# A change to a kernel

A Trainium2 kernel in Tile. Each change is traced through the code before it is run; then its result is given, and at the end why.

## The inputs

From the reference program:

~~~python
D_MODEL = 1024
BATCH = 1
SEQ = 1024
DEPTH = 1
ML_H = 4
ML_HD = D_MODEL // 8
ML_W = ML_H * ML_HD
ML_CONV = 4
ML_CHUNK = 64
ATT_H = 8
ATT_KV = 2
ATT_HD = 64
ATT_W = ATT_H * ATT_HD
WINDOW = 128
ATT_BLOCK = WINDOW
ROPE_THETA = 10000.0
MIX_W = ML_W + ATT_W
IN_COLS = 4 * ML_W + 2 * ML_H + ATT_W + 2 * ATT_KV * ATT_HD
D_FF = 2816
FFN_CONV = 3
N_MOD = 6
RMS_EPS = 1e-6
kernel_name = "hybrid_mlstm_swa_convffn_layer"
_drawn_inputs = setup_inputs
def setup_inputs(seed: int = 0) -> dict:
    key = jax.random.key(seed)
    ks = jax.random.split(key, 24)
    f32 = jnp.float32
    nrm = lambda k, shp, s: jax.random.normal(k, shp, f32) * s
    gain = lambda k, shp: 1.0 + 0.05 * jax.random.normal(k, shp, f32)
    L = DEPTH
    f_bias = jnp.linspace(3.0, 6.0, ML_H, dtype=f32)[None, :] + nrm(ks[7], (L, ML_H), 0.1)
    return {
        "x": nrm(ks[0], (BATCH, SEQ, D_MODEL), 1.0),
        "c": nrm(ks[1], (BATCH, D_MODEL), 1.0),
        "w_ada": nrm(ks[2], (L, D_MODEL, N_MOD * D_MODEL), 0.5 * D_MODEL ** -0.5),
        "b_ada": nrm(ks[3], (L, N_MOD * D_MODEL), 0.02),
        "pre_mix_g": gain(ks[4], (L, D_MODEL)),
        "w_in": nrm(ks[5], (L, D_MODEL, IN_COLS), D_MODEL ** -0.5),
        "ml_conv_w": nrm(ks[6], (L, ML_CONV, 2 * ML_W), ML_CONV ** -0.5),
        "ml_conv_b": nrm(ks[8], (L, 2 * ML_W), 0.02),
        "ml_i_b": nrm(ks[9], (L, ML_H), 0.1),
        "ml_f_b": f_bias,
        "ml_norm_g": gain(ks[10], (L, ML_H, ML_HD)),
        "attn_sinks": nrm(ks[11], (L, ATT_H), 1.0),
        "attn_norm_g": gain(ks[12], (L, ATT_W)),
        "w_out": nrm(ks[13], (L, MIX_W, D_MODEL), MIX_W ** -0.5),
        "post_mix_g": gain(ks[14], (L, D_MODEL)),
        "pre_ffn_g": gain(ks[15], (L, D_MODEL)),
        "w_up": nrm(ks[16], (L, D_MODEL, 2 * D_FF), D_MODEL ** -0.5),
        "ffn_conv_w": nrm(ks[17], (L, FFN_CONV, 2 * D_FF), FFN_CONV ** -0.5),
        "ffn_conv_b": nrm(ks[18], (L, 2 * D_FF), 0.02),
        "w_down": nrm(ks[19], (L, D_FF, D_MODEL), D_FF ** -0.5),
        "post_ffn_g": gain(ks[20], (L, D_MODEL)),
    }
def setup_inputs(seed=0):
    import zlib
    import numpy as np
    out = dict(_drawn_inputs(seed))
    spreads = {}
    factors = {'pre_mix_g': 3.941,
     'ml_conv_b': 64.0,
     'ml_i_b': 200.0,
     'ml_norm_g': 7.908,
     'attn_sinks': 22.9,
     'attn_norm_g': 4.366,
     'post_mix_g': 4.058,
     'pre_ffn_g': 2.942,
     'ffn_conv_b': 7.449,
     'post_ffn_g': 4.208}
    for name, (base, spread) in spreads.items():
        noise = np.random.default_rng([zlib.crc32(name.encode()), seed]).standard_normal(out[name].shape)
        drawn = base * np.exp(spread * noise) if base else spread * noise
        out[name] = __import__('jax').numpy.asarray(drawn.astype(out[name].dtype))
    for name, factor in factors.items():
        out[name] = (out[name] * factor).astype(out[name].dtype)
    return out
~~~

## The kernel

This version passes the check below. Parts that the changes do not touch are left out, as marked.

~~~python
import math
from contextlib import ExitStack
import numpy as np
import concourse.bass as bass
import concourse.tile as tile
from concourse import mybir
from concourse._compat import with_exitstack
F32 = mybir.dt.float32
F32R = mybir.dt.float32r
AF = mybir.ActivationFunctionType
ALU = mybir.AluOpType
AX = mybir.AxisListType
PSUM = bass.MemoryType.PSUM
DRAM = bass.MemoryType.DRAM
P = 128
D = 1024
S = 1024
NB = S // P
KD = D // P
ML_H = 4
HD = 128
ATT_H = 8
DFF = 2816
NFF = DFF // P
EPS = 1e-6
NEG = -1e30
C_BADA = 0
C_PREMIX = C_BADA + 48
C_PREFFN = C_PREMIX + 8
C_POSTMIX = C_PREFFN + 8
C_POSTFFN = C_POSTMIX + 8
C_MIXG = C_POSTFFN + 8
C_MLCW = C_MIXG + 8
C_MLCB = C_MLCW + 32
C_FCW = C_MLCB + 8
C_FCB = C_FCW + 3 * 2 * NFF
NCOL = C_FCB + 2 * NFF
K_ID = 0
K_COS = K_ID + 128
K_SIN = K_COS + 256
NCONST = K_SIN + 256
VG = 264
VW = HD + 2
ATT0 = ML_H * VW
MIXC = ATT0 + 512
# ... lines 46 to 62 left out
):
    nc = tc.nc
    V, A, G, T = nc.vector, nc.scalar, nc.gpsimd, nc.tensor
    def f(ap):
        return ap.bitcast(F32)
    def bc(ap, axis, shape):
        return ap.unsqueeze(axis).to_broadcast(shape)
    def split(hi, lo, src, eng=V):
        A.copy(hi, src)
        eng.tensor_tensor(lo, src, f(hi), op=ALU.subtract)
    def mm3(ps, lh, ll, rh, rl, first, last):
        T.matmul(ps, lh, rh, start=first, stop=False)
        T.matmul(ps, lh, rl, start=False, stop=False)
        T.matmul(ps, ll, rh, start=False, stop=last)
    def rstd_of(dst, ssq, n):
        G.tensor_scalar(dst, ssq, 1.0 / n, EPS, op0=ALU.mult, op1=ALU.add)
        G.tensor_tensor(dst, dst, neghalf[:, : dst.shape[1]], op=ALU.pow)
    cp = ctx.enter_context(tc.tile_pool(name="const", bufs=1))
    drp = ctx.enter_context(tc.tile_pool(name="scratch", bufs=1, space=DRAM))
    ident = cp.tile([P, P], F32, name="ident")
    cv = cp.tile([P, NCOL], F32, name="cv")
    rw = cp.tile([P, 16], F32, name="rw")
    ones = cp.tile([P, P], F32, name="ones")
    neghalf = cp.tile([P, 8], F32, name="neghalf")
    mod = cp.tile([P, 48], F32, name="mod")
    gains = cp.tile([P, 4, 8], F32, name="gains")
    nsink = cp.tile([P, 8], F32, name="nsink")
    g_mix, g_ffn, p_mix, p_ffn = (gains[:, i, :] for i in range(4))
    g_dram = drp.tile([2, D], F32, name="g_dram")
    u_dram = drp.tile([32, P], F32, name="u_dram")
    x1_dram = drp.tile([S, D], F32, name="x1_dram")
    hp = ctx.enter_context(tc.tile_pool(name="hT", bufs=1))
    mixp = ctx.enter_context(tc.tile_pool(name="mix", bufs=1))
    wp = ctx.enter_context(tc.tile_pool(name="w", bufs=1))
    px = ctx.enter_context(tc.tile_pool(name="psum_x", bufs=1, space=PSUM))
    adap = tc.alloc_tile_pool(name="ada", bufs=1, side="right")
    py = tc.alloc_tile_pool(name="psum_y", bufs=1, space=PSUM)
    mm = lambda name: px.tile([P, 512], F32, tag="mm", bufs=2, name=name)
    pB = lambda name: px.tile([P, 512], F32, tag="B", bufs=2, name=name)
    pA = lambda name: py.tile([P, 512], F32, tag="A", bufs=2, name=name)
    pC = lambda name: py.tile([P, 512], F32, tag="C", bufs=2, name=name)
    def block_tile(b, name):
        return mixp.tile([P, MIXC], F32, tag=f"mix{b}", name=name)
    def transposed_pair(i, name):
        return tuple(hp.tile([P, KD, 512], F32R, tag=f"{part}{i}", name=f"{name}{part}{i}") for part in ("hi", "lo"))
    def w_raw(name):
        return wp.tile([P, 4 * VG], F32, tag="raw", bufs=3, name=name)
    def w_pair(name):
        return tuple(wp.tile([P, 4 * VG], F32R, tag=part, bufs=3, name=f"{name}{part}") for part in ("hi", "lo"))
    def w_unit(src, w, name, engs=(V,), dst=None):
        raw = w_raw(f"{name}raw")
        nc.sync.dma_start(raw[:, :w], src)
        hi, lo = (dst or w_pair)(name)
        n = w // len(engs)
        for i, eng in enumerate(engs):
            s = slice(i * n, (i + 1) * n)
            split(hi[:, s], lo[:, s], raw[:, s], eng)
        return hi, lo
    cb = adap.tile([P, D], F32, name="cb")
    kp = tc.alloc_tile_pool(name="keys", bufs=1, side="right")
    khi = kp.tile([P, 2, S], F32R, name="khi")
    klo = kp.tile([P, 2, S], F32R, name="klo")
    G.memset(f(khi), 0.0)
    G.memset(f(klo), 0.0)
    ap0 = tc.alloc_tile_pool(name="start", bufs=1, side="right")
    xT = ap0.tile([P, KD, S], F32, name="xT")
    crow, cth = (ap0.tile([P, D], F32, tag=f"w{i}", name=n)[0:1, :] for i, n in enumerate(("crow", "cth")))
    nc.scalar.dma_start(crow, c)
    half = cp.tile([1, P], F32, name="half")
# ... lines 132 to 134 left out
    A.activation(cth, crow, AF.Tanh, scale=0.5)
    V.scalar_tensor_tensor(crow, cth, 1.0, crow, op0=ALU.add, op1=ALU.mult)
    for h in range(2):
        ps = mm(f"cb{h}")
        T.matmul(ps, half, crow[:, 512 * h : 512 * (h + 1)], start=True, stop=True)
        A.copy(cb[:, 512 * h : 512 * (h + 1)], ps)
    def ada_chunk(j, w, pool):
        nc.sync.dma_start(w, w_ada[j * P : (j + 1) * P, :])
        if pool:
            G.tensor_tensor(w, w, cb, op=ALU.mult)
            A.activation(w, w, AF.Copy, accum_out=mod[:, j : j + 1])
        else:
            V.scalar_tensor_tensor(w, w, 1.0, cb, op0=ALU.mult, op1=ALU.mult, accum_out=mod[:, j : j + 1])
    def mod_shift(part, k0, k1):
        s = slice(8 * part + k0, 8 * part + k1)
        V.tensor_tensor(mod[:, s], mod[:, s], cv[:, C_BADA + 8 * part + k0 : C_BADA + 8 * part + k1], op=ALU.add)
    def mod_gain(dst, part, base, k0, k1, plus):
        mod_shift(part, k0, k1)
        V.scalar_tensor_tensor(
            dst[:, k0:k1], mod[:, 8 * part + k0 : 8 * part + k1], plus,
            cv[:, base + k0 : base + k1], op0=ALU.add, op1=ALU.mult,
        )
    units = []
    NU = 22
    def ensure(n):
        while len(units) < min(n, NU):
            u = len(units)
            if u in (2, 3):
                units.append(w_unit(w_vg[u - 2], 4 * VG, f"w{u}"))
            else:
                units.append(w_unit(w_in[u if u < 2 else u - 2], 1024, f"w{u}", (G if u >= 10 else V,)))
    hT = [transposed_pair(i, "hT") for i in range(2)]
    ssq = cp.tile([P, NB], F32, name="ssq")
    rst = cp.tile([P, NB], F32, name="rst")
# ... lines 169 to 188 left out
    gb = cp.tile([P, KD], F32, name="gb")
    V.scalar_tensor_tensor(gb, cv[:, C_BADA + 8 : C_BADA + 16], 1.0, cv[:, C_PREMIX : C_PREMIX + 8], op0=ALU.add, op1=ALU.mult)
    def ada_tile(i, j):
        i = i if i < 10 else (i - 10) ^ 1
        if i < 2:
            return ap0.tile([P, D], F32, tag=f"w{i}", name=f"ada{j}")
        return block_tile(i - 2, f"ada{j}")[:, :D]
# ... lines 196 to 211 left out
    def ada_bg(n):
        for _ in range(n):
            j = ada_left.pop(0)
            ada_chunk(j, lp.tile([P, D], F32, tag="w", bufs=3, name=f"ada{j}"), False)
    def token_group(u, n, evac):
        (h0, l0), (h1, l1) = units[u], units[u + 1]
        uh = [h0[:, : 4 * n].rearrange("p (k n) -> p k n", k=4), h1[:, : 4 * n].rearrange("p (k n) -> p k n", k=4)]
        ul = [l0[:, : 4 * n].rearrange("p (k n) -> p k n", k=4), l1[:, : 4 * n].rearrange("p (k n) -> p k n", k=4)]
        for b in range(NB):
            hi, lo = hT[b // 4]
            ts = slice((b % 4) * P, (b % 4 + 1) * P)
            ps = mm(f"tg{u}_{b}")
            for k in range(KD):
                mm3(ps[:, :n], hi[:, k, ts], lo[:, k, ts], uh[k // 4][:, k % 4, :], ul[k // 4][:, k % 4, :], k == 0, k == KD - 1)
            evac(b, ps)
# ... lines 227 to 236 left out
    mix = [block_tile(b, f"mix{b}") for b in range(NB)]
    vscale = 0.25 / math.sqrt(HD)
    def mix_v(b):
        return mix[b][:, :ATT0].rearrange("p (h v) -> p h v", h=ML_H)
    def mix_chunk(b, k):
        return mix_v(b)[:, k, :HD] if k < ML_H else mix[b][:, ATT0 + (k - ML_H) * P : ATT0 + (k - ML_H + 1) * P]
    ap_ = tc.alloc_tile_pool(name="att", bufs=1, side="right")
    vat = ap_.tile([P, NB, P], F32, name="vat")
    trig = ap_.tile([P, 2, NB, 32], F32, name="trig")
    nc.scalar.dma_start(trig.rearrange("p t b f -> p (t b f)"), consts[:, K_COS:])
    cos, sin = trig[:, 0], trig[:, 1]
    gates = cp.tile([P, 64], F32, name="gates")
    def rope(dst, src, b, nh):
        cb_ = cos[:, b, :].unsqueeze(1).unsqueeze(1).to_broadcast([P, nh, 2, 32])
        sb_ = sin[:, b, :].unsqueeze(1).to_broadcast([P, nh, 32])
        ta = ap_.tile([P, 256], F32, tag="ra", bufs=2, name=f"ra{b}_{nh}")
        tb = ap_.tile([P, 256], F32, tag="rb", bufs=2, name=f"rb{b}_{nh}")
        ta = ta[:, : nh * 64].rearrange("p (h t f) -> p h t f", h=nh, t=2)
        tb = tb[:, : nh * 64].rearrange("p (h t f) -> p h t f", h=nh, t=2)
        V.tensor_tensor(ta, src, cb_, op=ALU.mult)
        V.tensor_tensor(tb[:, :, 0, :], src[:, :, 1, :], sb_, op=ALU.mult)
        V.tensor_tensor(tb[:, :, 1, :], src[:, :, 0, :], sb_, op=ALU.mult)
        G.tensor_tensor(dst[:, :, 0, :], ta[:, :, 0, :], tb[:, :, 0, :], op=ALU.subtract)
        G.tensor_tensor(dst[:, :, 1, :], ta[:, :, 1, :], tb[:, :, 1, :], op=ALU.add)
    def kv_evac(b, ps):
        kr = ap_.tile([P, 256], F32, tag="qr", bufs=2, name=f"kr{b}")
        rope(kr[:, :P].rearrange("p (h t f) -> p h t f", h=2, t=2),
             ps[:, :P].rearrange("p (h t f) -> p h t f", h=2, t=2), b, 2)
        A.copy(vat[:, b, :], ps[:, P : 2 * P])
        pk = pB(f"pk{b}")
        T.transpose(pk[:, :P], kr[:, :P], ident)
        ts = slice(b * P, (b + 1) * P)
        for g in range(2):
            r = slice(64 * g, 64 * g + 64)
            A.copy(khi[r, g, ts], pk[r, :P])
            V.tensor_tensor(klo[r, g, ts], pk[r, :P], f(khi[r, g, ts]), op=ALU.subtract)
    masks = ap_.tile([P, 2, P], F32, name="masks")
# ... lines 274 to 276 left out
    rsta = cp.tile([P, NB], F32, name="rsta")
    def att_front(gi, b, ps):
        qr = ap_.tile([P, 256], F32, tag="qr", bufs=2, name=f"qr{gi}_{b}")
# ... lines 280 to 284 left out
        qhi = ap_.tile([P, 256], F32R, tag="qhi", bufs=2, name=f"qhi{gi}_{b}")
        qlo = ap_.tile([P, 256], F32R, tag="qlo", bufs=2, name=f"qlo{gi}_{b}")
        A.activation(qhi, pq[:, :256], AF.Copy, scale=0.125)
        V.scalar_tensor_tensor(qlo, pq[:, :256], 0.125, f(qhi), op0=ALU.mult, op1=ALU.subtract)
        den = ap_.tile([P, 4], F32, tag="den", bufs=3, name=f"den{gi}_{b}")
        ngm = ap_.tile([P, 4], F32, tag="ngm", bufs=3, name=f"ngm{gi}_{b}")
        mx = ap_.tile([P, 4], F32, tag="mx", bufs=3, name=f"mx{gi}_{b}")
        es = ap_.tile([P, 4], F32, tag="es", bufs=3, name=f"es{gi}_{b}")
        sinks = rw[:, 8:16].rearrange("p (v j) -> p j v", v=2)[:, 2 * gi : 2 * gi + 2, :]
        nsk = nsink.rearrange("p (v j) -> p j v", v=2)[:, 2 * gi : 2 * gi + 2, :]
        sm = ap_.tile([P, 4, P], F32, tag="sm", bufs=3, name=f"sm{gi}_{b}")
        kn = P if b == 0 else 2 * P
        ks = slice((b + 1) * P - kn, (b + 1) * P)
        for i in range(2):
# ... lines 299 to 304 left out
            else:
                raw = ap_.tile([P, 2, 2 * P], F32, tag="sr", bufs=3, name=f"sr{gi}_{b}_{i}")
# ... lines 307 to 311 left out
        V.tensor_reduce(mx, sm, axis=AX.X, op=ALU.max)
# ... lines 313 to 317 left out
        V.tensor_tensor(den, den, es, op=ALU.add)
        V.reciprocal(den, den)
        return sm, den
    def att_back(gi, b, sm, den):
# ... lines 322 to 325 left out
        for m in range(2) if b else (1,):
            pT = ap_.tile([P, 4, P], F32, tag="pT", bufs=4, name=f"pT{gi}_{b}_{m}")
# ... lines 328 to 344 left out
        if gi == 1:
            sq = ap_.tile([P, 4, P], F32, tag="sm", bufs=3, name=f"asq{b}")
# ... lines 347 to 352 left out
    def v_group(u, p):
        def ev(b, ps):
            A.activation(mix_v(b)[:, 2 * p : 2 * p + 2, :HD], ps[:, :256].rearrange("p (h v) -> p h v", h=2), AF.Copy, scale=vscale)
            if p == 0:
                V.tensor_tensor(gates.rearrange("p (g b) -> p g b", g=8)[:, :, b], ps[:, 256:264], rw[:, 0:8], op=ALU.add)
            else:
                ada_bg(2)
        token_group(u, VG if p == 0 else 256, ev)
# ... lines 361 to 364 left out
    def att_group(u, gi):
        pending = []
        def ev(b, ps):
            pending.append((gi, b, *att_front(gi, b, ps)))
            if len(pending) > 1:
                att_back(*pending.pop(0))
        token_group(u, 256, ev)
        att_back(*pending.pop(0))
# ... lines 373 to 377 left out
    tA = gp.tile([P, 32], F32, name="lgA")
    tB = gp.tile([P, 32], F32, name="lgB")
    tC = gp.tile([P, 32], F32, name="lgC")
    V.scalar_tensor_tensor(tA, gf_, -1.0, gf_, op0=ALU.mult, op1=ALU.min)
    A.activation(tA, tA, AF.Exp)
    V.tensor_scalar(tB, tA, 2.0, None, op0=ALU.add)
    V.reciprocal(tB, tB)
    V.tensor_tensor(tA, tA, tB, op=ALU.mult)
    V.tensor_tensor(tB, tA, tA, op=ALU.mult)
# ... lines 387 to 389 left out
    V.scalar_tensor_tensor(tC, tC, 1.0, tA, op0=ALU.add, op1=ALU.mult)
    V.tensor_scalar(tA, gf_, 0.0, None, op0=ALU.min)
# ... lines 392 to 395 left out
    R = 32
    irow = gp.tile([R, P], F32, name="irow")
    brow = gp.tile([R, P], F32, name="brow")
    arow = gp.tile([R, P], F32, name="arow")
    crow = gp.tile([R, P], F32, name="crow")
    urow = gp.tile([R, P], F32, name="urow")
# ... lines 402 to 404 left out
    V.tensor_tensor(arow, irow, brow, op=ALU.subtract)
    V.tensor_tensor_scan(crow, arow, arow, NEG, op0=ALU.max, op1=ALU.max)
    t1 = gp.tile([R, R], F32, name="gt1")
    t2 = gp.tile([R, R], F32, name="gt2")
    t3 = gp.tile([R, R], F32, name="gt3")
    mrow = gp.tile([R, R], F32, name="mrow")
    mcol = gp.tile([R, R], F32, name="mcol")
# ... lines 412 to 426 left out
    V.tensor_tensor(brow, urow, brow, op=ALU.subtract)
# ... lines 428 to 430 left out
    A.activation(wrow, arow, AF.Exp, bias=urow[:, P - 1 : P])
# ... lines 432 to 435 left out
    gcol = cp.tile([P, 5, 32], F32, name="gcol")
# ... lines 437 to 446 left out
    lp = tc.alloc_tile_pool(name="ml", bufs=1, side="right")
    ensure(10)
    v_group(8, 1)
    def conv_chunk(u, ch, name):
        hi, lo = units[u]
        hi = hi[:, :1024].rearrange("p (k n) -> p k n", k=8)
        lo = lo[:, :1024].rearrange("p (k n) -> p k n", k=8)
        ub = (wp if name[0] == "q" else lp).tile([P, 4 + S], F32, tag="ub", bufs=1, name=f"ub{name}")
# ... lines 455 to 460 left out
        y = lp.tile([P, S], F32, tag="cy", bufs=1, name=f"cy{name}")
        z = lp.tile([P, S], F32, tag=f"z{name[0]}", bufs=2, name=f"z{name}")
# ... lines 463 to 466 left out
        A.activation(z, y, AF.Tanh, scale=0.5)
        V.scalar_tensor_tensor(z, z, 1.0, y, op0=ALU.add, op1=ALU.mult)
        return z
    def ml_head(h, q, k):
        ub = lp.tile([P, NB, P], F32, tag="U", bufs=1, name=f"U{h}")
# ... lines 472 to 475 left out
        sums = lp.tile([P, 8], F32, tag="sums", bufs=2, name=f"sums{h}")
        den = lp.tile([P, 8], F32, tag="mden", bufs=2, name=f"mden{h}")
        tmp = lp.tile([P, 8], F32, tag="mtmp", bufs=2, name=f"mtmp{h}")
        Cst = None
        for g in range(2):
            cs = slice(8 * h + 4 * g, 8 * h + 4 * g + 4)
            us = ub[:, 4 * g : 4 * g + 4, :]
            dm = lp.tile([P, 4, P], F32, tag="dm", bufs=2, name=f"dm{h}_{g}")
# ... lines 484 to 486 left out
            qw = lp.tile([P, 4, P], F32, tag="qw", bufs=2, name=f"qw{h}_{g}")
# ... lines 488 to 496 left out
            sq = lp.tile([P, 4, P], F32, tag="sq", bufs=2, name=f"sq{h}_{g}")
            V.tensor_tensor(sq, pS.rearrange("p (a b) -> p a b", a=4), dm, op=ALU.mult)
            kw = lp.tile([P, 4, P], F32, tag="kw", bufs=2, name=f"kw{h}_{g}")
            V.tensor_tensor(kw, pK.rearrange("p (a b) -> p a b", a=4), bc(ws_c[:, cs], 2, [P, 4, P]), op=ALU.mult)
            for i in range(4):
# ... lines 502 to 507 left out
                if b < NB - 1:
                    st = pB(f"st{h}_{b}")
                    T.matmul(st[:, : HD + 1], kw[:, i, :], v, start=True, stop=True)
                    Cn = lp.tile([P, 130], F32, tag="C", bufs=3, name=f"C{h}_{b}")
# ... lines 512 to 518 left out
                jk = lp.tile([P, P], F32, tag="jk", bufs=1, name=f"jk{h}_{b}")
# ... lines 520 to 531 left out
    def o_group(u, p):
        def ev(b, ps):
            g3 = ps[:, :256].rearrange("p (h v) -> p h v", h=2)
            A.activation(g3, g3, AF.Tanh, scale=0.5)
            ms = mix_v(b)[:, 2 * p : 2 * p + 2, :HD]
            V.scalar_tensor_tensor(ms, g3, 1.0, ms, op0=ALU.add, op1=ALU.mult)
        token_group(u, 256, ev)
# ... lines 539 to 552 left out
    op = tc.alloc_tile_pool(name="wout", bufs=1, side="right")
# ... lines 554 to 559 left out
    prow = op.tile([8, 2, P], F32, name="prow")
# ... lines 561 to 565 left out
    def row_broadcast(i, name):
        t = wp.tile([P, 4 + S], F32, tag="ub", name=name)[:, :D]
        nc.sync.dma_start(t, g_dram[i : i + 1, :].to_broadcast([P, D]))
        return t
# ... lines 570 to 574 left out
    for k in range(KD):
        raw = w_raw(f"woraw{k}")
        nc.sync.dma_start(raw[:, :D], w_out[k * P : (k + 1) * P, :])
        wo.append([op.tile([P, D], F32R, name=f"wo{part}{k}") for part in ("hi", "lo")])
        split(*wo[k], raw[:, :D], G if k % 2 == 0 else V)
    o_group(u + 2, 1)
    h2T = [transposed_pair(i, "h2T") for i in range(2)]
    py = tc.alloc_tile_pool(name="psum_z", bufs=1, space=PSUM)
    ssb = cp.tile([P, 2, NB], F32, name="ssb")
    rsb = cp.tile([P, 2, NB], F32, name="rsb")
    def mix_t(b):
        mhi, mlo = (t[:, :D].rearrange("p (a b) -> p a b", a=KD) for t in w_pair(f"mt{b}"))
        for h in range(2):
            ps = pB(f"mtp{b}_{h}")
            for i in range(4):
                k = 4 * h + i
                T.transpose(ps[:, i * P : (i + 1) * P], mix_chunk(b, k), ident)
            for i in range(4):
                k = 4 * h + i
                gc = cv[:, C_MIXG + k : C_MIXG + k + 1]
                A.activation(mhi[:, k, :], ps[:, i * P : (i + 1) * P], AF.Copy, scale=gc)
                V.scalar_tensor_tensor(mlo[:, k, :], ps[:, i * P : (i + 1) * P], gc, f(mhi[:, k, :]), op0=ALU.mult, op1=ALU.subtract)
        return mhi, mlo
    rounds = [(2 * r, 2 * r + 1) for r in range(NFF // 2 - 2)] + [tuple(range(NFF - 4, NFF))]
    order = []
    for r, js in enumerate(rounds):
        order += [("u", j) for j in js]
        if r > 0:
            at = len(order) - (len(js) - 2)
            order.insert(at, ("d", r - 1))
    order.append(("d", len(rounds) - 1))
    flat = []
    for kind, j in order:
        flat += [2 * j, 2 * j + 1] if kind == "u" else [("d", i) for i in rounds[j]]
    got = {}
    def extra(name):
        return tuple(fp.tile([P, D], F32R, tag=f"x{part}", bufs=2, name=f"{name}{part}") for part in ("hi", "lo"))
    def fensure(n):
        while len(got) < min(n, len(flat)):
            u = flat[len(got)]
            if isinstance(u, tuple):
                got[u] = w_unit(w_down[u[1] * P : (u[1] + 1) * P, :], D, f"fd{u[1]}", dst=extra if u[1] >= NFF - 2 else None)
            else:
                got[u] = w_unit(w_up[u], D, f"fu{u}")
    def funit(u):
        fensure(flat.index(u) + 2)
        return got[u]
    mts = [mix_t(0)]
    for b in range(NB):
# ... lines 624 to 626 left out
        if b == NB - 2:
            fensure(1)
        xb = w_raw(f"xr{b}")[:, :D]
        nc.sync.dma_start(xb, x[b * P : (b + 1) * P, :])
        y = py.tile([P, D], F32, tag="u", bufs=2, name=f"y{b}")
        for h in range(2):
            for k in range(KD):
                cs = slice(512 * h, 512 * (h + 1))
                mm3(y[:, cs], mhi[:, k, :], mlo[:, k, :], wo[k][0][:, cs], wo[k][1][:, cs], k == 0, k == KD - 1)
        t = block_tile(b, f"t{b}")[:, :D]
        A.activation(t, y, AF.Square, accum_out=ssb[:, 0, b : b + 1])
# ... lines 638 to 640 left out
        V.tensor_tensor(xb, xb, t, op=ALU.add)
        nc.scalar.dma_start(x1_dram[b * P : (b + 1) * P, :], xb)
        t = block_tile(b, f"tq{b}")[:, :D]
        A.activation(t, xb, AF.Square, accum_out=ssb[:, 1, b : b + 1])
        rstd_of(rsb[:, 1, b : b + 1], ssb[:, 1, b : b + 1], D)
        t = block_tile(b, f"tn{b}")[:, :D]
        A.activation(t, xb, AF.Copy, scale=rsb[:, 1, b : b + 1])
        hi, lo = h2T[b // 4]
        ts = slice((b % 4) * P, (b % 4 + 1) * P)
        for h in range(2):
# ... lines 651 to 654 left out
            for i in range(4):
                k = 4 * h + i
                e, src = th[:, i * P : (i + 1) * P], ps[:, i * P : (i + 1) * P]
# ... lines 658 to 661 left out
            split(hi[:, 4 * h : 4 * h + 4, ts], lo[:, 4 * h : 4 * h + 4, ts], th.rearrange("p (a b) -> p a b", a=4))
    op.release()
    fp = tc.alloc_tile_pool(name="ffn", bufs=1, side="right")
    acc = [block_tile(b, f"acc{b}")[:, :D] for b in range(NB)]
    aT = {}
    def conv3(pss, ch, t):
        w = lambda i: cv[:, C_FCW + 3 * ch + i : C_FCW + 3 * ch + i + 1]
        n = S // len(pss)
        for i, ps in enumerate(pss):
            A.activation(t[:, n * i : n * (i + 1)], ps, AF.Identity, bias=cv[:, C_FCB + ch : C_FCB + ch + 1], scale=w(2))
        for tap in (1, 0):
            sh = 2 - tap
            for i, ps in enumerate(pss):
                end = min(n * (i + 1) + sh, S)
                to = t[:, n * i + sh : end]
                V.scalar_tensor_tensor(to, ps[:, : end - n * i - sh], w(tap), to, op0=ALU.mult, op1=ALU.add)
    def up(j):
        tt = []
        for v in range(2):
            hi, lo = (t[:, :D].rearrange("p (k n) -> p k n", k=KD) for t in funit(2 * j + v))
            if (j, v) == (1, 0):
                pss = [pB(f"u{j}_{v}_{t}") for t in range(2)]
                banks = pss
            else:
                pss = [py.tile([P, S], F32, tag="u", bufs=2, name=f"u{j}_{v}")]
                banks = [pss[0][:, :512], pss[0][:, 512:]]
            for t in range(2):
                for k in range(KD):
                    mm3(banks[t], hi[:, k, :], lo[:, k, :], h2T[t][0][:, k, :], h2T[t][1][:, k, :], k == 0, k == KD - 1)
            tv = fp.tile([P, S], F32, tag=f"t{v}", bufs=2, name=f"t{j}_{v}")
            conv3(pss, v * NFF + j, tv)
            tt.append(tv)
        A.activation(tt[0], tt[0], AF.Gelu_apprx_tanh)
        V.tensor_tensor(tt[0], tt[0], tt[1], op=ALU.mult)
        ahi = fp.tile([P, S], F32R, tag="ahi", bufs=4, name=f"ahi{j}")
        alo = fp.tile([P, S], F32R, tag="alo", bufs=4, name=f"alo{j}")
        split(ahi, alo, tt[0])
        aT[j] = (ahi, alo)
    g2b = row_broadcast(1, "g2b")
    halves = [slice(512 * h, 512 * (h + 1)) for h in range(2)]
    def down(r):
        dw = [funit(("d", j)) for j in rounds[r]]
        last = r == len(rounds) - 1
        if last:
            x1s = []
            for b in range(NB):
                tag = ("t0", "t1")[b // 2 % 2]
                x1s.append(fp.tile([P, D], F32, tag=tag, bufs=2, name=f"x1_{b}"))
                nc.sync.dma_start(x1s[b], x1_dram[b * P : (b + 1) * P, :])
            junk, yg = (hp.tile([P, KD, 512], F32, tag=tag, name=tag) for tag in ("hi0", "lo0"))
        for b in range(NB):
            ts = slice(b * P, (b + 1) * P)
            for h, cs in enumerate(halves):
                ps = (mm if h == 0 else pB)(f"d{r}_{b}_{h}")
                for k, j in enumerate(rounds[r]):
                    ah, al = aT[j]
                    mm3(ps, ah[:, ts], al[:, ts], dw[k][0][:, cs], dw[k][1][:, cs], k == 0, k == len(dw) - 1)
                if r == 0:
                    A.copy(acc[b][:, cs], ps)
                else:
                    V.tensor_tensor(acc[b][:, cs], acc[b][:, cs], ps, op=ALU.add)
                if last:
                    A.activation(junk[:, 2 * (b % 4) + h, :], acc[b][:, cs], AF.Square, accum_out=ssb[:, h, b : b + 1])
                    V.tensor_tensor(yg[:, 2 * (b % 4) + h, :], acc[b][:, cs], g2b[:, cs], op=ALU.mult)
            if last:
                s2, rs = ssb[:, :, b], rsb[:, 0, b : b + 1]
                G.tensor_scalar(rs, s2[:, 0:1], 1.0 / D, EPS, op0=ALU.mult, op1=ALU.add)
                G.tensor_scalar(rs, s2[:, 1:2], 1.0 / D, rs, op0=ALU.mult, op1=ALU.add)
                G.tensor_tensor(rs, rs, neghalf[:, 0:1], op=ALU.pow)
                for h, cs in enumerate(halves):
                    V.scalar_tensor_tensor(acc[b][:, cs], yg[:, 2 * (b % 4) + h, :], rs, x1s[b][:, cs], op0=ALU.mult, op1=ALU.add)
                    (nc.sync if cs.start == 0 else nc.scalar).dma_start(out[ts, cs], acc[b][:, cs])
    for kind, j in order:
        if kind == "d":
            down(j)
        else:
            up(j)
    fp.release()
    py.release()
def _constants():
    k = np.zeros((P, NCONST), np.float32)
    k[:, K_ID : K_ID + P] = np.eye(P, dtype=np.float32)
    half = 32
    inv = (10000.0 ** (-np.arange(half) / half)).astype(np.float32)
    ang = np.arange(S, dtype=np.float32)[:, None] * inv[None, :]
    for base, fn in ((K_COS, np.cos), (K_SIN, np.sin)):
        t = fn(ang.astype(np.float64)).astype(np.float32).reshape(NB, P, half)
        k[:, base : base + NB * half] = t.transpose(1, 0, 2).reshape(P, NB * half)
    return k
def _columns(v):
    return v.reshape(-1, P).T
# ... lines 753 to 768 left out
    w_up = g["w_up"][0].reshape(KD, P, 2, NFF, P).transpose(3, 2, 1, 0, 4).reshape(2 * NFF, P, D)
    cv = np.concatenate(
        [
            _columns(g["b_ada"][0]),
            _columns(g["pre_mix_g"][0]),
            _columns(g["pre_ffn_g"][0]),
            _columns(g["post_mix_g"][0]),
# ... lines 776 to 799 left out
def kernel(**inputs):
# ... lines 801 to 804 left out
    for name, a in _layout(inputs).items():
        a = np.ascontiguousarray(a)
        arrays[f"in_{name}_dram"] = a
        args.append(nc.dram_tensor(f"in_{name}_dram", a.shape, mybir.dt.from_np(a.dtype), kind="ExternalInput").ap())
    args.append(nc.dram_tensor("out_dram", (S, D), F32, kind="ExternalOutput").ap())
# ... lines 810 to 814 left out
~~~

## The check

Each version is built for the chip and then run in the instruction-level simulator with its race detector on. The run must end, and the outputs must be finite and agree with the reference within bounds. A version can fail by a data race, a semaphore race, a deadlock, NaN or inf, wrong values, a read of memory that it has not written, or a refusal by the build. The simulator fills memory that was never written with NaN and refuses most reads of bytes that still belong to an earlier tile. Tile gives a tile its slot at its first write; tiles of one tag take their slots in the order in which the code first writes them, while other ready work may be reordered; a deadlock over slots is found when the kernel is built.

## Change 1, to the kernel above

~~~diff
--- before.py
+++ after.py
@@ -578,10 +578,15 @@
         wo.append([op.tile([P, D], F32R, name=f"wo{part}{k}") for part in ("hi", "lo")])
         split(*wo[k], raw[:, :D], G if k % 2 == 0 else V)
     o_group(u + 2, 1)
-    h2T = [transposed_pair(i, "h2T") for i in range(2)]
     py = tc.alloc_tile_pool(name="psum_z", bufs=1, space=PSUM)
+    pU = lambda name: py.tile([P, D], F32, tag="u", bufs=2, name=name)
+    halves = [slice(512 * h, 512 * (h + 1)) for h in range(2)]
     ssb = cp.tile([P, 2, NB], F32, name="ssb")
     rsb = cp.tile([P, 2, NB], F32, name="rsb")
+    def pair_tile(pool, tag, name):
+        return pool.tile([P, 2, 4, 512], F32R, tag=tag, name=name)
+    A11, A12 = pair_tile(hp, "hi0", "A11"), pair_tile(hp, "lo0", "A12")
+    F = [hp.tile([P, KD, 512], F32, tag=tag, name=f"F{i}") for i, tag in enumerate(("hi1", "lo1"))]
     def mix_t(b):
         mhi, mlo = (t[:, :D].rearrange("p (a b) -> p a b", a=KD) for t in w_pair(f"mt{b}"))
         for h in range(2):
@@ -595,43 +600,70 @@
                 A.activation(mhi[:, k, :], ps[:, i * P : (i + 1) * P], AF.Copy, scale=gc)
                 V.scalar_tensor_tensor(mlo[:, k, :], ps[:, i * P : (i + 1) * P], gc, f(mhi[:, k, :]), op0=ALU.mult, op1=ALU.subtract)
         return mhi, mlo
-    rounds = [(2 * r, 2 * r + 1) for r in range(NFF // 2 - 2)] + [tuple(range(NFF - 4, NFF))]
-    order = []
-    for r, js in enumerate(rounds):
-        order += [("u", j) for j in js]
-        if r > 0:
-            at = len(order) - (len(js) - 2)
-            order.insert(at, ("d", r - 1))
-    order.append(("d", len(rounds) - 1))
-    flat = []
-    for kind, j in order:
-        flat += [2 * j, 2 * j + 1] if kind == "u" else [("d", i) for i in rounds[j]]
-    got = {}
-    def extra(name):
-        return tuple(fp.tile([P, D], F32R, tag=f"x{part}", bufs=2, name=f"{name}{part}") for part in ("hi", "lo"))
+    EARLY = 3
+    flat = [(j, i) for j in range(EARLY) for i in (1, 2)]
+    for j in range(NFF):
+        flat += [(j, i) for i in ((1, 2, 6, 5, 7, 3, 4) if j >= EARLY else (6, 5, 7, 3, 4))]
+    raws, tees, wq = {}, {}, {}
+    wslots = {}
+    def w_slot(n, name):
+        if n < 6:
+            tag = ("hi", "lo")[n % 2]
+        elif n < 6 + 5:
+            tag = "hi"
+        else:
+            i = (n - 11) % 7
+            if i in (1, 3, 5, 6):
+                if "l" not in wslots:
+                    wslots["l"] = hp.tile([P, 4, 2, 512], F32R, tag="lo1", name="wl")
+                return wslots["l"][:, (1, 3, 5, 6).index(i)]
+            tag = "hi"
+        return wp.tile([P, 4 * VG], F32R, tag=tag, bufs=3, name=name)[:, :D].rearrange("p (a b) -> p a b", a=2)
+    def up_raw(j, v):
+        if (j, v) not in raws:
+            raws[j, v] = w_raw(f"fu{j}_{v}")[:, :D]
+            nc.sync.dma_start(raws[j, v], w_up[2 * j + v])
+        return raws[j, v]
+    def up_tees(j):
+        if j not in tees:
+            g, v = up_raw(j, 0), up_raw(j, 1)
+            t12, t34 = (mixp.tile([P, MIXC], F32, tag=f"mix{3 + i}", name=f"T{j}_{i}") for i in range(2))
+            t = [t12[:, :512], t12[:, 512:D], t34[:, :512], t34[:, 512:D]]
+            b11, b21, b12, b22 = g[:, :512], g[:, 512:], v[:, :512], v[:, 512:]
+            V.tensor_tensor(t[0], b12, b11, op=ALU.subtract)
+            V.tensor_tensor(t[1], b22, t[0], op=ALU.subtract)
+            V.tensor_tensor(t[2], b22, b12, op=ALU.subtract)
+            V.tensor_tensor(t[3], b21, t[1], op=ALU.subtract)
+            tees[j] = t
+        return tees[j]
     def fensure(n):
-        while len(got) < min(n, len(flat)):
-            u = flat[len(got)]
-            if isinstance(u, tuple):
-                got[u] = w_unit(w_down[u[1] * P : (u[1] + 1) * P, :], D, f"fd{u[1]}", dst=extra if u[1] >= NFF - 2 else None)
-            else:
-                got[u] = w_unit(w_up[u], D, f"fu{u}")
-    def funit(u):
-        fensure(flat.index(u) + 2)
-        return got[u]
+        for at in range(len(wq), min(n, len(flat))):
+            j, i = flat[at]
+            src = {
+                1: lambda: up_raw(j, 0)[:, :512],
+                2: lambda: up_raw(j, 0)[:, 512:],
+                3: lambda: up_raw(j, 1)[:, 512:],
+                4: lambda: up_tees(j)[3],
+                5: lambda: up_tees(j)[0],
+                6: lambda: up_tees(j)[1],
+                7: lambda: up_tees(j)[2],
+            }[i]()
+            w = w_slot(at, f"w{j}_{i}")
+            split(w[:, 0], w[:, 1], src)
+            wq[j, i] = w
     mts = [mix_t(0)]
     for b in range(NB):
         if b + 1 < NB:
             mts.append(mix_t(b + 1))
         mhi, mlo = mts[b]
         if b == NB - 2:
-            fensure(1)
+            up_tees(0)
+            fensure(2)
         xb = w_raw(f"xr{b}")[:, :D]
         nc.sync.dma_start(xb, x[b * P : (b + 1) * P, :])
-        y = py.tile([P, D], F32, tag="u", bufs=2, name=f"y{b}")
-        for h in range(2):
+        y = pU(f"y{b}")
+        for cs in halves:
             for k in range(KD):
-                cs = slice(512 * h, 512 * (h + 1))
                 mm3(y[:, cs], mhi[:, k, :], mlo[:, k, :], wo[k][0][:, cs], wo[k][1][:, cs], k == 0, k == KD - 1)
         t = block_tile(b, f"t{b}")[:, :D]
         A.activation(t, y, AF.Square, accum_out=ssb[:, 0, b : b + 1])
@@ -645,7 +677,6 @@
         rstd_of(rsb[:, 1, b : b + 1], ssb[:, 1, b : b + 1], D)
         t = block_tile(b, f"tn{b}")[:, :D]
         A.activation(t, xb, AF.Copy, scale=rsb[:, 1, b : b + 1])
-        hi, lo = h2T[b // 4]
         ts = slice((b % 4) * P, (b % 4 + 1) * P)
         for h in range(2):
             ps = mm(f"ht{b}_{h}")
@@ -654,89 +685,255 @@
                 T.transpose(ps[:, i * P : (i + 1) * P], th[:, i * P : (i + 1) * P], ident)
             for i in range(4):
                 k = 4 * h + i
-                e, src = th[:, i * P : (i + 1) * P], ps[:, i * P : (i + 1) * P]
+                e, src = F[b // 4][:, k, ts], ps[:, i * P : (i + 1) * P]
                 if h == 0:
                     V.tensor_scalar(e, src, g_ffn[:, k : k + 1], mod[:, 24 + k : 25 + k], op0=ALU.mult, op1=ALU.add)
                 else:
                     A.activation(e, src, AF.Identity, bias=mod[:, 24 + k : 25 + k], scale=g_ffn[:, k : k + 1])
-            split(hi[:, 4 * h : 4 * h + 4, ts], lo[:, 4 * h : 4 * h + 4, ts], th.rearrange("p (a b) -> p a b", a=4))
+            if b < 4:
+                a = (A11, A12)[h]
+                split(a[:, 0, :, ts], a[:, 1, :, ts], F[0][:, 4 * h : 4 * h + 4, ts])
     op.release()
-    fp = tc.alloc_tile_pool(name="ffn", bufs=1, side="right")
-    acc = [block_tile(b, f"acc{b}")[:, :D] for b in range(NB)]
-    aT = {}
-    def conv3(pss, ch, t):
+    sp = tc.alloc_tile_pool(name="sums", bufs=1, side="right")
+    S1, S2, S3, S4 = (pair_tile(sp, f"S{i}", f"S{i}") for i in (1, 2, 3, 4))
+    def half_tiles(tag, name):
+        t = mixp.tile([P, MIXC], F32, tag=tag, name=name)
+        return t[:, :512], t[:, 512:D]
+    for b in range(4):
+        ts = slice(b * P, (b + 1) * P)
+        f11, f12, f21, f22 = F[0][:, :4, ts], F[0][:, 4:, ts], F[1][:, :4, ts], F[1][:, 4:, ts]
+        s1, s2, s3, s4 = (t.rearrange("p (a b) -> p a b", a=4) for i in (1, 2) for t in half_tiles(f"mix{i}", f"s{i}_{b}"))
+        V.tensor_tensor(s1, f21, f22, op=ALU.add)
+        V.tensor_tensor(s2, s1, f11, op=ALU.subtract)
+        V.tensor_tensor(s3, f11, f21, op=ALU.subtract)
+        V.tensor_tensor(s4, f12, s2, op=ALU.subtract)
+        for s, dst in ((s2, S2), (s1, S1), (s3, S3), (s4, S4)):
+            split(dst[:, 0, :, ts], dst[:, 1, :, ts], s)
+    A22 = pair_tile(hp, "hi1", "A22")
+    for k in range(4):
+        split(A22[:, 0, k, :], A22[:, 1, k, :], F[1][:, 4 + k, :])
+    left = {1: A11, 2: A12, 3: S4, 4: A22, 5: S1, 6: S2, 7: S3}
+    def up_product(ps, j, i, first, last):
+        fensure(flat.index((j, i)) + 6)
+        w, a = wq[j, i], left[i]
+        for k in range(4):
+            ks = slice(k * P, (k + 1) * P)
+            st, en = first and k == 0, last and k == 3
+            T.matmul(ps, w[:, 0, ks], a[:, 0, k, :], start=st, stop=False, skip_group_check=True)
+            T.matmul(ps, w[:, 0, ks], a[:, 1, k, :], start=False, stop=False, skip_group_check=True)
+            T.matmul(ps, w[:, 1, ks], a[:, 0, k, :], start=False, stop=en, skip_group_check=True)
+    def conv3(src, ch, t):
         w = lambda i: cv[:, C_FCW + 3 * ch + i : C_FCW + 3 * ch + i + 1]
-        n = S // len(pss)
-        for i, ps in enumerate(pss):
-            A.activation(t[:, n * i : n * (i + 1)], ps, AF.Identity, bias=cv[:, C_FCB + ch : C_FCB + ch + 1], scale=w(2))
+        A.activation(t, src, AF.Identity, bias=cv[:, C_FCB + ch : C_FCB + ch + 1], scale=w(2))
         for tap in (1, 0):
             sh = 2 - tap
-            for i, ps in enumerate(pss):
-                end = min(n * (i + 1) + sh, S)
-                to = t[:, n * i + sh : end]
-                V.scalar_tensor_tensor(to, ps[:, : end - n * i - sh], w(tap), to, op0=ALU.mult, op1=ALU.add)
+            V.scalar_tensor_tensor(t[:, sh:], src[:, : S - sh], w(tap), t[:, sh:], op0=ALU.mult, op1=ALU.add)
+    NP = 11
+    a_dram = drp.tile([7, NP, P, 512], F32, name="a_dram")
+    PLANE = {1: 0, 7: 1, 2: 2, 4: 3, 5: 4, 6: 5, 3: 6}
+    aT = {}
+    def ff_tile(tag, name):
+        pool, kw = (wp, dict(bufs=1)) if tag == "ub" else (wp, dict(bufs=3)) if tag == "lo" else (mixp, {})
+        n = {"ub": 4 + S, "lo": 4 * VG}.get(tag, MIXC)
+        return pool.tile([P, n], F32, tag=tag, name=name, **kw)[:, :D]
+    gate_c = {}
+    def up_early(j):
+        ps = mm(f"e{j}")
+        ug = ff_tile(("mix0", "ub", "lo")[j], f"ug{j}")
+        up_product(ps, j, 1, True, True)
+        A.copy(ug[:, 512:], ps)
+        up_product(ps, j, 2, False, True)
+        A.copy(ug[:, :512], ps)
+        gate_c[j] = ug
     def up(j):
-        tt = []
-        for v in range(2):
-            hi, lo = (t[:, :D].rearrange("p (k n) -> p k n", k=KD) for t in funit(2 * j + v))
-            if (j, v) == (1, 0):
-                pss = [pB(f"u{j}_{v}_{t}") for t in range(2)]
-                banks = pss
+        px_, py_ = mm(f"X{j}"), pU(f"Y{j}")[:, :512]
+        uv = ff_tile("mix1", f"uv{j}")
+        p1, p5 = half_tiles("mix2", f"q{j}")
+        if j < EARLY:
+            ug = gate_c[j]
+            T.matmul(px_, ident, ug[:, 512:], start=True, stop=True, skip_group_check=True)
+        else:
+            ug = ff_tile("mix0", f"ug{j}")
+            pz = pB(f"Z{j}")
+            up_product(px_, j, 1, True, True)
+            A.copy(p1, px_)
+            up_product(pz, j, 2, True, True)
+            V.tensor_tensor(ug[:, :512], p1, pz, op=ALU.add)
+        up_product(px_, j, 6, False, True)
+        u2 = p1
+        A.copy(u2, px_)
+        up_product(py_, j, 5, True, True)
+        A.copy(p5, py_)
+        up_product(px_, j, 7, False, True)
+        V.tensor_tensor(uv[:, 512:], p5, px_, op=ALU.add)
+        up_product(py_, j, 3, False, True)
+        V.tensor_tensor(uv[:, :512], u2, py_, op=ALU.add)
+        up_product(px_, j, 4, False, True)
+        A.copy(ug[:, 512:], px_)
+        yv = ff_tile("mix5", f"yv{j}")
+        yg = ff_tile("mix7" if j % 2 else ("mix6", "ub")[j // 2 % 2], f"yg{j}")
+        conv3(uv, NFF + j, yv)
+        conv3(ug, j, yg)
+        A.activation(yg, yg, AF.Gelu_apprx_tanh)
+        V.tensor_tensor(yg, yg, yv, op=ALU.mult)
+        aT[j] = yg
+        if j % 2:
+            r = j // 2
+            e, o = aT[j - 1], aT[j]
+            a11, a21, a12, a22 = e[:, :512], e[:, 512:], o[:, :512], o[:, 512:]
+            s12, s4 = ff_tile("lo", f"s12_{r}"), ff_tile("lo", f"s4_{r}")[:, :512]
+            V.tensor_tensor(s12[:, :512], a21, a22, op=ALU.add)
+            V.tensor_tensor(a21, a11, a21, op=ALU.subtract)
+            V.tensor_tensor(s12[:, 512:], s12[:, :512], a11, op=ALU.subtract)
+            V.tensor_tensor(s4, a12, s12[:, 512:], op=ALU.subtract)
+            for p, t in ((0, e), (2, o), (4, s12)):
+                nc.sync.dma_start(a_dram[p : p + 2, r].rearrange("a p c -> p a c"), t.rearrange("p (a c) -> p a c", a=2))
+            nc.sync.dma_start(a_dram[6, r], s4)
+    for j in range(EARLY):
+        up_early(j)
+    for j in range(NFF):
+        up(j)
+    sp.release()
+    dp = tc.alloc_tile_pool(name="down", bufs=1, side="right")
+    STREAM = 4
+    rb = {}
+    def resident(r):
+        if r not in rb:
+            if r < 6:
+                if r % 2 == 0:
+                    rb[r] = hp.tile([P, 2, 4, 512], F32, tag=("hi0", "lo0", "hi1")[r // 2], name=f"rb{r}")
+                    rb[r + 1] = rb[r][:, 1]
+                    rb[r] = rb[r][:, 0]
             else:
-                pss = [py.tile([P, S], F32, tag="u", bufs=2, name=f"u{j}_{v}")]
-                banks = [pss[0][:, :512], pss[0][:, 512:]]
-            for t in range(2):
-                for k in range(KD):
-                    mm3(banks[t], hi[:, k, :], lo[:, k, :], h2T[t][0][:, k, :], h2T[t][1][:, k, :], k == 0, k == KD - 1)
-            tv = fp.tile([P, S], F32, tag=f"t{v}", bufs=2, name=f"t{j}_{v}")
-            conv3(pss, v * NFF + j, tv)
-            tt.append(tv)
-        A.activation(tt[0], tt[0], AF.Gelu_apprx_tanh)
-        V.tensor_tensor(tt[0], tt[0], tt[1], op=ALU.mult)
-        ahi = fp.tile([P, S], F32R, tag="ahi", bufs=4, name=f"ahi{j}")
-        alo = fp.tile([P, S], F32R, tag="alo", bufs=4, name=f"alo{j}")
-        split(ahi, alo, tt[0])
-        aT[j] = (ahi, alo)
+                rb[r] = dp.tile([P, 4, 512], F32, name=f"rb{r}")
+        return rb[r]
+    def w_quarter(dst, r, q):
+        c = 2 * r + q // 2
+        nc.sync.dma_start(dst, w_down[c * P : (c + 1) * P, halves[q % 2]])
+    units = [(i, r) for i in (1, 2, 5, 6, 7, 3, 4) for r in range(NP)]
+    uq, araw = {}, {}
+    def d_slot(name):
+        n = len(uq) * 2 + (name[0] == "B")
+        i = n % 10
+        if i >= 6:
+            return wslots["l"][:, i - 6]
+        return wp.tile([P, 4 * VG], F32R, tag=("hi", "lo")[i % 2], bufs=3, name=name)[:, :D].rearrange("p (a b) -> p a b", a=2)
+    def d_source(i, r):
+        if i == 1 and r < STREAM:
+            t = w_raw(f"ra{i}_{r}")[:, :D]
+            nc.sync.dma_start(t[:, :512], a_dram[PLANE[i], r])
+            w_quarter(t[:, 512:], r, 0)
+            return t[:, :512], t[:, 512:]
+        if (i, r) not in araw:
+            t = w_raw(f"ra{i}_{r}")[:, :D].rearrange("p (a c) -> p a c", a=2)
+            n = min(2, NP - r)
+            nc.sync.dma_start(t[:, :n], a_dram[PLANE[i], r : r + n].rearrange("a p c -> p a c"))
+            for m in range(n):
+                araw[i, r + m] = t[:, m]
+        q = resident(r)
+        if i == 1:
+            w_quarter(q[:, 0], r, 0)
+        elif i == 2:
+            if r < STREAM:
+                w_quarter(q[:, 0], r, 0)
+            w_quarter(q[:, 2], r, 2)
+        elif i == 5:
+            w_quarter(q[:, 1], r, 1)
+            V.tensor_tensor(q[:, 0], q[:, 1], q[:, 0], op=ALU.subtract)
+        elif i == 6:
+            w_quarter(q[:, 3], r, 3)
+            V.tensor_tensor(q[:, 0], q[:, 3], q[:, 0], op=ALU.subtract)
+            V.tensor_tensor(q[:, 1], q[:, 3], q[:, 1], op=ALU.subtract)
+        elif i == 3:
+            V.tensor_tensor(q[:, 2], q[:, 2], q[:, 0], op=ALU.subtract)
+        return araw[i, r], q[:, {1: 0, 2: 2, 5: 0, 6: 0, 7: 1, 3: 3, 4: 2}[i]]
+    def densure(n):
+        for at in range(len(uq), min(n, len(units))):
+            i, r = units[at]
+            a, w = d_source(i, r)
+            pair = []
+            for part, src in (("A", a), ("B", w)):
+                t = d_slot(f"{part}{i}_{r}")
+                split(t[:, 0], t[:, 1], src)
+                pair.append(t)
+            uq[i, r] = pair
+    def d_unit(ps, i, r, first, last, tbs):
+        a, w = uq[i, r]
+        for tb in tbs:
+            ts = slice(tb * P, (tb + 1) * P)
+            T.matmul(ps[tb], a[:, 0, ts], w[:, 0], start=first and r == 0, stop=False, skip_group_check=True)
+            T.matmul(ps[tb], a[:, 0, ts], w[:, 1], start=False, stop=False, skip_group_check=True)
+            T.matmul(ps[tb], a[:, 1, ts], w[:, 0], start=False, stop=last and r == NP - 1, skip_group_check=True)
+    def d_product(ps, i, first, n=NP):
+        for r in range(n):
+            densure(units.index((i, r)) + 4)
+            d_unit(ps, i, r, first, True, range(4))
+    def d_banks(name):
+        u = pU(f"{name}u")
+        return [mm(f"{name}0"), pB(f"{name}1"), u[:, :512], u[:, 512:]]
+    densure(2)
+    X = d_banks("dx")
+    d_product(X, 1, True)
+    sn = [t for i in (0, 1) for t in half_tiles(f"mix{i}", f"p1_{i}")]
+    for tb in range(4):
+        A.copy(sn[tb], X[tb])
+    Z = d_banks("dz")
+    d_product(Z, 2, True)
+    y0 = [dp.tile([P, D], F32, name=f"y0_{tb}") for tb in range(4)]
+    c22 = [dp.tile([P, 512], F32, name=f"c22_{tb}") for tb in range(4)]
+    for tb in range(4):
+        V.tensor_tensor(y0[tb][:, :512], sn[tb], Z[tb], op=ALU.add)
+    Y = Z
+    d_product(Y, 5, True)
+    s5 = [t for i in (2, 3) for t in half_tiles(f"mix{i}", f"p5_{i}")]
+    for tb in range(4):
+        A.copy(s5[tb], Y[tb])
+    d_product(X, 6, False)
+    for tb in range(4):
+        A.copy(sn[tb], X[tb])
+    d_product(X, 7, False)
     g2b = row_broadcast(1, "g2b")
-    halves = [slice(512 * h, 512 * (h + 1)) for h in range(2)]
-    def down(r):
-        dw = [funit(("d", j)) for j in rounds[r]]
-        last = r == len(rounds) - 1
-        if last:
-            x1s = []
-            for b in range(NB):
-                tag = ("t0", "t1")[b // 2 % 2]
-                x1s.append(fp.tile([P, D], F32, tag=tag, bufs=2, name=f"x1_{b}"))
-                nc.sync.dma_start(x1s[b], x1_dram[b * P : (b + 1) * P, :])
-            junk, yg = (hp.tile([P, KD, 512], F32, tag=tag, name=tag) for tag in ("hi0", "lo0"))
-        for b in range(NB):
-            ts = slice(b * P, (b + 1) * P)
-            for h, cs in enumerate(halves):
-                ps = (mm if h == 0 else pB)(f"d{r}_{b}_{h}")
-                for k, j in enumerate(rounds[r]):
-                    ah, al = aT[j]
-                    mm3(ps, ah[:, ts], al[:, ts], dw[k][0][:, cs], dw[k][1][:, cs], k == 0, k == len(dw) - 1)
-                if r == 0:
-                    A.copy(acc[b][:, cs], ps)
-                else:
-                    V.tensor_tensor(acc[b][:, cs], acc[b][:, cs], ps, op=ALU.add)
-                if last:
-                    A.activation(junk[:, 2 * (b % 4) + h, :], acc[b][:, cs], AF.Square, accum_out=ssb[:, h, b : b + 1])
-                    V.tensor_tensor(yg[:, 2 * (b % 4) + h, :], acc[b][:, cs], g2b[:, cs], op=ALU.mult)
-            if last:
-                s2, rs = ssb[:, :, b], rsb[:, 0, b : b + 1]
-                G.tensor_scalar(rs, s2[:, 0:1], 1.0 / D, EPS, op0=ALU.mult, op1=ALU.add)
-                G.tensor_scalar(rs, s2[:, 1:2], 1.0 / D, rs, op0=ALU.mult, op1=ALU.add)
-                G.tensor_tensor(rs, rs, neghalf[:, 0:1], op=ALU.pow)
-                for h, cs in enumerate(halves):
-                    V.scalar_tensor_tensor(acc[b][:, cs], yg[:, 2 * (b % 4) + h, :], rs, x1s[b][:, cs], op0=ALU.mult, op1=ALU.add)
-                    (nc.sync if cs.start == 0 else nc.scalar).dma_start(out[ts, cs], acc[b][:, cs])
-    for kind, j in order:
-        if kind == "d":
-            down(j)
-        else:
-            up(j)
-    fp.release()
+    x1s = []
+    for tb in range(4):
+        V.tensor_tensor(c22[tb], s5[tb], X[tb], op=ALU.add)
+        A.activation(s5[tb], c22[tb], AF.Square, accum_out=ssb[:, 1, 4 + tb : 5 + tb])
+        V.tensor_tensor(c22[tb], c22[tb], g2b[:, 512:], op=ALU.mult)
+        x1s.append(ff_tile(f"mix{4 + tb}", f"x1_{tb}"))
+        nc.sync.dma_start(x1s[tb], x1_dram[tb * P : (tb + 1) * P, :])
+    d_product(Y, 3, False)
+    for tb in range(4):
+        V.tensor_tensor(y0[tb][:, 512:], sn[tb], Y[tb], op=ALU.add)
+    TAIL = 4
+    d_product(X, 4, False, NP - TAIL)
+    for r in range(NP - TAIL, NP):
+        densure(units.index((4, r)) + 1)
+    for tb in range(4):
+        junk = ff_tile("mix0", f"junk{tb}")
+        rs = rsb[:, 0, tb : tb + 1]
+        A.activation(junk, y0[tb], AF.Square, accum_out=ssb[:, 0, tb : tb + 1])
+        rstd_of(rs, ssb[:, 0, tb : tb + 1], D)
+        V.tensor_tensor(y0[tb], y0[tb], g2b, op=ALU.mult)
+        V.scalar_tensor_tensor(y0[tb], y0[tb], rs, x1s[tb], op0=ALU.mult, op1=ALU.add)
+        nc.sync.dma_start(out[tb * P : (tb + 1) * P, :], y0[tb])
+    x1s = []
+    for tb in range(4):
+        x1s.append(ff_tile(f"mix{4 + tb}", f"x1_{4 + tb}"))
+        nc.sync.dma_start(x1s[tb], x1_dram[(4 + tb) * P : (5 + tb) * P, :])
+    for tb in range(4):
+        b = 4 + tb
+        for r in range(NP - TAIL, NP):
+            d_unit(X, 4, r, False, True, [tb])
+        yg, junk = half_tiles(f"mix{1 + tb % 2}", f"fin{tb}")
+        s2, rs = ssb[:, :, b], rsb[:, 0, b : b + 1]
+        A.activation(junk, X[tb], AF.Square, accum_out=ssb[:, 0, b : b + 1])
+        V.tensor_tensor(yg, X[tb], g2b[:, :512], op=ALU.mult)
+        G.tensor_scalar(rs, s2[:, 0:1], 1.0 / D, EPS, op0=ALU.mult, op1=ALU.add)
+        G.tensor_scalar(rs, s2[:, 1:2], 1.0 / D, rs, op0=ALU.mult, op1=ALU.add)
+        G.tensor_tensor(rs, rs, neghalf[:, 0:1], op=ALU.pow)
+        for h, src in enumerate((yg, c22[tb])):
+            V.scalar_tensor_tensor(src, src, rs, x1s[tb][:, halves[h]], op0=ALU.mult, op1=ALU.add)
+            (nc.sync, nc.scalar)[h].dma_start(out[b * P : (b + 1) * P, halves[h]], src)
+    dp.release()
     py.release()
 def _constants():
     k = np.zeros((P, NCONST), np.float32)
~~~

### Trace

1. Hunks, in order.
- h2T goes. `pU` (tag "u", 2 bufs) and `halves` come. A11/A12 take tags hi0/lo0, and F[0]/F[1] take hi1/lo1 as F32.
- `rounds`, `got` and `extra` give way to `flat`, `w_slot`, `up_raw`, `up_tees`, `fensure`. These use wp tags raw/hi/lo, hp tag lo1 (`wl`), and mix3/mix4.
- At b == 6: `up_tees(0)`, `fensure(2)`.
- The normed transposes now land in F; for b < 4 they are split into A11/A12.
- Pool `sums` (S1..S4), A22 on hi1, `up_product`, `up_early`, a new `up`, and DRAM tile `a_dram`.
- Pool `down`, `resident`, `d_source`, `d_slot`, and a seven-product down phase on all eight banks.

2. Is the seven-product scheme right for up? The printed layout makes w_up[2j+v] a [P, k*128+n] array, so `g[:, :512]` is B11 (gate, lower K), `g[:, 512:]` is B21, and v holds B12 and B22. t0=B12-B11, t1=B22-t0, t2=B22-B12, t3=B21-t1. S1=A21+A22, S2=S1-A11, S3=A11-A21, S4=A12-S2. In `up`, px goes P1, +P6 (U2), +P7 (U3), +P4; py goes P5, +P3. So uv upper = P5+U3 = C22, uv lower = U2+P5+P3 = C12, ug upper = U3+A22(B21-T2) = C21, ug lower = P1+P2 = C11. All four match the Winograd identities, signs included.

3. Early path, j = 0..2: `ug[:, 512:]` holds P1, the bank goes on to P1+P2, and `T.matmul(px_, ident, ug[:, 512:], start=True...)` reloads P1. The operands are both F32, as in the existing `half` matmul. The upper half is overwritten only by the last copy. This is consistent.

4. PSUM bits: does a `start=False` after a stop still add? The Trainium skill's PSUM page says `last_mm` has no effect and the bits stay until the next `first_mm` in that bank. px_, py_ and pz each sit in their own bank, and every first product starts. Reads between products are separated by Tile's dependences. In the down phase, X and Z are mm + B + two halves of u, four banks each, with one start per bank. mm 2 + B 2 + u 2×2 is 8 banks.

5. Product order against `flat`: indices 0..5 are (0,1),(0,2),(1,1),(1,2),(2,1),(2,2); 6..10 are j=0: 6,5,7,3,4; from 21 on, 1,2,6,5,7,3,4. The calls in `up_early` and `up` come in the same order.

6. Does tag hi deadlock? With lookahead to m+5, at m=2 w7 needs the slot of w2, which product 2 has yet to read. Product 2 needs only w2, A11 and a mm bank, nothing that follows w7, so it can run first. w9 waits for product 6, w10 for 7, w11 for 8, w13 for 9, w15 for 10; each of those uses earlier tiles. In the steady cycle of 7, unit m+5 reuses the slot of m-2, and the same holds for the four slices of `wl`. There is no cycle.

7. Does tag raw (3 slots) deadlock? The order is xr5, fu0_0, fu0_1, xr6, xr7, fu1_0, fu2_0, fu1_1, fu2_1, fu3_0. fu0_0 frees after w0, w1 and the tees. With fu0_1, fu1_0 and fu2_0 live, fu1_1 can get only fu0_1's slot, after w9 has read B22. w9 waits for product 6, which needs tees(0) only. fu2_1 then takes fu1_0's slot once tees(1) is done, and fu3_0 takes fu2_0's. This advances.

8. Tags lo and ub: the lo order is w1, w3, w5, ug2, s12_0, s4_0, s12_1. s12_1 can have ug2's slot, read out in up(2), one step earlier. ub: the earlier broadcast, then ug1 (done in up(1)), yg2, yg6 and so on, then g2b. Each holder ends before the next first write.

9. hp: A22 on hi1 follows F[0], whose last reader is the sums loop, written before the A22 splits. `wl` on lo1 follows F[1], whose last readers are the A22 splits; its first write is w12, after `up_early` starts. `fensure(2)` at b == 6 reaches only w0 and w1, so no write asks for lo1 while F[1] is being filled.

10. mix tags: T on 3 and 4 at b = 6 comes after tn3; tn4 is written at b = 4. s-tiles use 1 and 2; uv 1, p1/p5 2, ug 0, yv 5, yg 6/7. T1 waits for w10, hence for product 7. p1 is reused as u2 only after its V read. This closes without a cycle.

11. Space: the sums are close to the limit, so in bytes: hp 65536, wp 9×4224+4128 = 42144 (the 4112 of ub padded to 32), mix 8×4128 = 33024. The old ffn pool had t0/t1 4×4096, ahi/alo 8×4096, xhi/xlo 4×4096 = 65536. The new sums pool is 4×16384 = 65536. The down pool is 5×8192 + 4×4096 + 4×2048 = 65536. Neither exceeds the pool it replaces, and the rest is unchanged in size.

12. a_dram: e holds a11 and then S3 (a21 overwritten after S1 has read it), o holds a12 and a22, s12 holds S1 and S2, s4 holds S4. Planes 0..6 are therefore 11, S3, 12, 22, S1, S2, S4. `PLANE` maps 1→0, 7→1, 2→2, 4→3, 5→4, 6→5, 3→6, which agrees. r runs 0..10 and the last load has n=1, so no plane is read unwritten.

13. Resident weights, r = 0: i=1 streams B11. i=2 loads q0=B11 and q2=B21. i=5: q1=B12, q0=T1. i=6: q3=B22, q0=T2, q1=T3. i=7 reads q1. i=3: q2=B21-T2, returns q3. i=4 returns q2. r = 4: q0 is loaded at i=1 instead. r = 10 is in its own dp tile. For r = 1, 3, 5, rb exists because the even call sets both. Every quarter is written before it is read.

14. Down slots: units m..m+3 take 8 of 10 slots, and unit m+3 reuses unit m-2's. In the tail, units (4,7)..(4,10) are all held; (4,10) takes (4,5)'s, already consumed. So `d_unit` per tb reads live tiles.

15. Down result: y0 = [P1+P2, U2+P5+P3], c22 = P5+U3, X = U3+P4. Rows 0..511 use ssb[:,0,tb]; rows 512.. add ssb[:,0,b] and ssb[:,1,b], both written. sn on mix0 ends before junk, s5 on mix2 before fin1. x1_4.. on mix4 wait for the x1_0.. reads. No ring closes.

16. Operands: GpSimd touches only SBUF; V never gets two PSUM inputs (`p1, pz`; `p5, px_`; `acc` is gone). The new F32R operands are all outputs of `split`. Does `conv3` stay right? Taps shift by 1 and 2 over a whole 1024-column SBUF row, as before across halves.

17. The lines around `th` are left out; the visible use is only as the transpose source. att_back, att_front, conv_chunk, kernel, ml_head and the unprinted part of _layout are not touched.

18. Weighing: no fault was followed to a failure. The riskiest access is the raw slot of fu1_1, held by fu0_1 until w9, closed by product 6 needing only tees(0). The remaining doubt is rounding growth in the seven-product form, modest with the hi/lo split, and the builder's acceptance of `skip_group_check`. The forecast is a pass.

Verdict before the run: it passes the check (chance of passing: 80 in 100).

### Result

The version passed the check.

## Why change 1 passed

A near version deadlocked:

~~~text
DeadlockException: Deadlock detected!
Tile rb0_8876 (needed by I-8877, InstDMACopy from kernel.py::811) is waiting for a slot of tag 'hi0' of pool 'hT' (bufs=1); all of that tag's slots are held by A11_4629.
Tile rb2_8919 (needed by I-8920, InstDMACopy from kernel.py::811) is waiting for a slot of tag 'lo0' of pool 'hT' (bufs=1); all of that tag's slots are held by A12_4630.
Tile fu0_1_5650 (needed by I-5651, InstDMACopy from kernel.py::625) is waiting for a slot of tag 'raw' of pool 'w' (bufs=3); all of that tag's slots are held by fu0_0_5371, fu1_0_5621, fu2_0_5629.
[cut]
~~~

From that version to this one:

~~~diff
--- before.py
+++ after.py
@@ -658,4 +658,5 @@
         mhi, mlo = mts[b]
         if b == NB - 2:
+            up_tees(0)
             fensure(2)
         xb = w_raw(f"xr{b}")[:, :D]
~~~

The tight place is tag `raw`, with `bufs=3`. `up_tees(0)` needs both gate and value raws: `g, v = up_raw(j, 0), up_raw(j, 1)`.

In the passing order the first writes are fu0_0, fu0_1, xr6, xr7, fu1_0, fu2_0. The `up_tees(0)` call at `b == NB - 2` loads fu0_1 straight after fu0_0. The four differences and w0 and w1 can then finish, and fu0_0 can be released without waiting for anything that needs fu1_0 or fu2_0.

The near version lacks that call. There `fensure(2)` loads only fu0_0, and the first `up_product` asks for six units: (1,1) brings fu1_0 and (2,1) brings fu2_0. Only the seventh unit, (0,6), calls `up_tees(0)` and asks for fu0_1. The message names exactly fu0_0, fu1_0 and fu2_0 as the holders. fu0_0 still awaits the tees that need fu0_1; fu1_0 and fu2_0 await `up_tees(1)` and `up_tees(2)`, whose own second raws come later. The waits of rb0 for A11 and rb2 for A12 are consequences.

The order comes from the check's text: tiles of a tag are first written in code order. That a slot frees only after its holder's last reader fits the message, which lists tiles with readers still to come as the holders. Later, fu1_1 takes fu0_1's slot after w9.

The trace in hindsight. The forecast was right. Step 7 decided it: it gives the raw order with fu0_1 ahead of xr6 and frees fu0_0 "after w0, w1 and the tees", which is the release the near version never reaches. It did not say that the early `up_tees(0)` alone creates this order, and step 18 ranked fu1_1 as riskiest, whereas the near run failed at fu0_1. Step 4 is wrong in one count: X's banks have one start each, but Z's have two, from `d_product(Z, 2, True)` and, under the name Y, from `d_product(Y, 5, True)`; P5 needs that second start, so no fault follows. The end of step 7 is loose: the last reader of fu1_1 is w14, ahead in the code of tees(2), so fu3_0 can take fu1_1's slot and need not wait for fu2_0's. The other steps hold. The pass settles the doubts about rounding and `skip_group_check` for the build and the simulator; a chip was not run.

To carry over. When a unit stream prefetches raws in use order through a small slot ring, list the first writes of that tag. Check that each computation needing two raws gets its second one before later raws that still await second ones of their own fill every other slot of the tag.
